# A change to a kernel

A Trainium2 kernel in Tile for eight cores. Each change is traced through the code before it is run; then its result is given, and at the end why.

## The inputs

From the reference program:

~~~python
D_MODEL = 1024
BATCH = 1
SEQ = 512
DEPTH = 2
HEAD_DIM = 64
BLK = 128
GRID_W = 64
WIN_HEADS = 4
WIN_KV_HEADS = 2
WINDOW = 128
MLA_HEADS = 4
MLA_Q_RANK = 256
MLA_KV_RANK = 128
MLA_NOPE = 64
MLA_ROPE = 32
MLA_V = 64
AX_HEADS = 4
AX_KV_HEADS = 2
DIFF_HEADS = 4
DIFF_QK = 32
DIFF_V = 64
A_COLS = (WIN_HEADS + 2 * WIN_KV_HEADS) * HEAD_DIM
B_COLS = MLA_Q_RANK + MLA_KV_RANK + MLA_ROPE
C_COLS = (AX_HEADS + 2 * AX_KV_HEADS) * HEAD_DIM
D_COLS = DIFF_HEADS * (4 * DIFF_QK + DIFF_V)
N_IN = A_COLS + B_COLS + C_COLS + D_COLS
D_MIX = WIN_HEADS * HEAD_DIM + MLA_HEADS * MLA_V + AX_HEADS * HEAD_DIM + DIFF_HEADS * DIFF_V
D_FF = 2816
ROPE_BASE = 10000.0
NORM_EPS = 1e-5
NEG_INF = -1e30
kernel_name = "hybrid_parallel_heads_deepnorm_encoder"
_drawn_inputs = setup_float32
def setup_float32(seed: int = 0) -> dict:
    key = jax.random.key(0)
    ks = jax.random.split(key, 20)
    f32 = jnp.float32
    beta = (8 * DEPTH) ** -0.25
    def nrm(k, shape, scale):
        return jax.random.normal(k, shape, f32) * scale
    return {
        "x": nrm(ks[0], (BATCH, SEQ, D_MODEL), 1.0),
        "w_in": nrm(ks[1], (DEPTH, D_MODEL, N_IN), D_MODEL ** -0.5),
        "win_sink": nrm(ks[2], (DEPTH, WIN_HEADS), 0.5),
        "mla_q_norm": 1.0 + nrm(ks[3], (DEPTH, MLA_Q_RANK), 0.02),
        "mla_w_uq": nrm(ks[4], (DEPTH, MLA_Q_RANK, MLA_HEADS * (MLA_NOPE + MLA_ROPE)), MLA_Q_RANK ** -0.5),
        "mla_kv_norm": 1.0 + nrm(ks[5], (DEPTH, MLA_KV_RANK), 0.02),
        "mla_w_ukv": nrm(ks[6], (DEPTH, MLA_KV_RANK, MLA_HEADS * (MLA_NOPE + MLA_V)), MLA_KV_RANK ** -0.5),
        "ax_q_norm": 1.0 + nrm(ks[7], (DEPTH, HEAD_DIM), 0.02),
        "ax_k_norm": 1.0 + nrm(ks[8], (DEPTH, HEAD_DIM), 0.02),
        "diff_lambda": nrm(ks[9], (DEPTH, 4, DIFF_QK), 0.1),
        "diff_subln": 1.0 + nrm(ks[10], (DEPTH, DIFF_V), 0.02),
        "w_out": nrm(ks[11], (DEPTH, D_MIX, D_MODEL), beta * D_MIX ** -0.5),
        "ffn_w_gu": nrm(ks[12], (DEPTH, 2, D_MODEL, 2 * D_FF), D_MODEL ** -0.5),
        "ffn_w_down": nrm(ks[13], (DEPTH, 2, D_FF, D_MODEL), beta * D_FF ** -0.5),
        "ln_g": 1.0 + nrm(ks[14], (DEPTH, 3, D_MODEL), 0.02),
        "ln_b": nrm(ks[15], (DEPTH, 3, D_MODEL), 0.02),
    }
def setup_float32(seed=0):
    import zlib
    import numpy as np
    out = dict(_drawn_inputs(seed))
    spreads = {}
    factors = {'win_sink': 8.0,
     'mla_q_norm': 8.0,
     'mla_kv_norm': 8.0,
     'ax_q_norm': 8.0,
     'ax_k_norm': 8.0,
     'diff_lambda': 4.214,
     'diff_subln': 8.0}
    for name, (base, spread) in spreads.items():
        noise = np.random.default_rng([zlib.crc32(name.encode()), seed]).standard_normal(out[name].shape)
        drawn = base * np.exp(spread * noise) if base else spread * noise
        out[name] = __import__('jax').numpy.asarray(drawn.astype(out[name].dtype))
    for name, factor in factors.items():
        out[name] = (out[name] * factor).astype(out[name].dtype)
    return out
def setup_inputs():
    return {k: jnp.asarray(v).astype(jnp.bfloat16) for k, v in setup_float32(0).items()}
~~~

## The kernel

This version passes the check below. Parts that the changes do not touch are left out, as marked.

~~~python
import math
import ml_dtypes
import numpy as np
import concourse.bass as bass
from concourse import mybir
F32 = mybir.dt.float32
F16 = mybir.dt.float16
BF16 = mybir.dt.bfloat16
ACT = mybir.ActivationFunctionType
OP = mybir.AluOpType
AX = mybir.AxisListType
NCORE = 8
GROUPS = [list(range(NCORE))]
S = 512
D = 1024
DFF = 2816
FF = DFF // NCORE
OWN = S // NCORE
NCH = 2
CT = OWN // NCH
CN = CT * NCORE
KT = D // 128
EPS = 1e-5
ALPHA = 4.0 ** 0.25
NPROJ = 2208
ROPE_BASE = 10000.0
FFM = [(0, 128), (128, 128), (256, 96)]
def input_shard_spec():
    ax = ("core_a", "core_b", "hbm")
    return {"x": (None, ax, None), "ffn_w_down": (None, None, ax, None)}
def _angles(pos, dim):
    inv = ROPE_BASE ** (-np.arange(0, dim, 2, dtype=np.float64) / dim)
    ang = pos.astype(np.float64)[:, None] * inv[None, :]
    return np.cos(ang), np.sin(ang)
def _host_tables():
    pos = np.arange(S)
# ... lines 37 to 39 left out
    dist_d = (-dist).astype(np.float16)
    dist_a = np.where(dist <= 128, -dist, -1e30).astype(ml_dtypes.bfloat16)
    c, s = _angles(pos, 32)
    mc = np.concatenate([c, c], 1)
    ms = np.concatenate([-s, s], 1)
    cr, sr = _angles(pos // 64, 32)
    cc, sc = _angles(pos % 64, 32)
    ac = np.concatenate([cr, cr, cc, cc], 1)
    as_ = np.concatenate([-sr, sr, -sc, sc], 1)
    rope = np.zeros((NCORE, 128, 4, OWN), np.float32)
    for r in range(NCORE):
        sl = slice(r * OWN, (r + 1) * OWN)
        rope[r, :, 0] = np.tile(mc[sl].T, (4, 1))
        rope[r, :, 1] = np.tile(ms[sl].T, (4, 1))
        rope[r, :, 2] = np.tile(ac[sl].T, (2, 1))
        rope[r, :, 3] = np.tile(as_[sl].T, (2, 1))
    rope = rope.reshape(NCORE * 128, 4 * OWN)
    eye = np.eye(128, dtype=np.float32)
    i64 = np.eye(64, dtype=np.float32)
    slopes = 2.0 ** (-(np.arange(8) + 1.0))
    f = np.zeros((128, 5, 128), np.float32)
    f[:, 0] = eye
    f[:, 1] = 0.5 * eye
    f[:, 2, 0:64] = np.concatenate([i64, i64], 0)
    f[:, 2] = 0.0
    for q in range(128):
        f[q, 2, (q // 64) * 32 + q % 32] = 1.0
    c16 = np.zeros((128, 3 + 4, 128), np.float32)
    c16[:, 0:3] = f[:, 0:3]
    for c in range(2):
        half = i64[:, 32 * c:32 * c + 32]
        for t in range(2):
            c16[0:64, 3 + 2 * c + t] = np.concatenate(
                [slopes[4 + 2 * t + hh] * half for hh in range(2) for _ in range(2)], 1)
    cb = np.zeros((128, 9, 128), np.float32)
    cb[:, 0] = eye
    cb[:, 1] = 1.0 / 1024
    cb[:, 2] = 1.0 / 256
    cb[:, 3] = 1.0 / 128
    cb[0:64, 4, 0:64] = 1.0 / 64
    cb[64:128, 4, 64:128] = 1.0 / 64
# ... lines 81 to 86 left out
    for h in range(4):
        for e in range(32):
            sel[h * 32 + e, h, 0, e] = sel[h * 32 + e, h, 0, 64 + e] = sel[h * 32 + e, h, 1, 32 + e] = 1.0
    return (dist_a, dist_d, rope, sel.reshape(128, -1).astype(np.float16),
            c16.reshape(128, -1).astype(np.float16),
            cb.reshape(128, -1).astype(ml_dtypes.bfloat16))
class Kern:
    def __init__(self, tc, ins, outs, es):
        self.tc, self.nc, self.ins, self.out = tc, tc.nc, ins, outs[0]
        nc = self.nc
        self.const = es(tc.sbuf_pool(name="const", bufs=1))
        self.wp = es(tc.sbuf_pool(name="weights", bufs=1))
        self.act = es(tc.sbuf_pool(name="acts", bufs=2))
        self.big = es(tc.psum_pool(name="pbig", bufs=6))
        self.small = es(tc.psum_pool(name="psmall", bufs=2))
        self.flip = 0
    def pbig(self):
        return self.big.tile([128, 512], F32, name="pb", tag="pb")
    def psmall(self):
        return self.small.tile([128, 512], F32, name="ps", tag="ps")
    def evac(self, out, in_):
        self.flip ^= 1
        if self.flip:
            self.nc.vector.tensor_copy(out, in_)
        else:
            self.nc.scalar.copy(out, in_)
    def exchange(self, dst, src, **kw):
        with self.tc.collective(replica_groups=GROUPS, shared_outs=[dst], sems=1) as cc:
            inc = cc.remote_dma_broadcast_einops(dst, src, remote_sem=cc.sems[0], **kw)
            cc.wait_inc(cc.sems[0], inc, acquire=[dst])
    def constants_a(self):
        nc = self.nc
        self.tabs = _host_tables()
        self.idb = self.const.tile([128, 128], BF16, name="idb")
        t = nc.inline_tensor(np.ascontiguousarray(self.tabs[5][:, 0:128]), name="tab_id")
        nc.scalar.dma_start(out=self.idb[:], in_=t[:, :])
        self.ident_b = self.idb
    def constants_b(self):
# ... lines 125 to 128 left out
        def load(dst, src):
            q.append(lambda: nc.sync.dma_start(out=dst, in_=src))
        self.cb = self.const.tile([128, 9, 128], BF16, name="cb")
        self.c16 = self.const.tile([128, 7, 128], F16, name="c16")
        self.tab_a = self.const.tile([64, 512], BF16, name="tab_a")
        self.tab_d = self.const.tile([64, 512], F16, name="tab_d")
        self.rope = self.const.tile([128, 4, OWN], F32, name="rope")
        self.sel = self.const.tile([128, 4, 2, 96], F16, name="sel")
        self.vec = vec = self.const.tile([128, 128], BF16, name="vec")
        self.row = row = self.const.tile([1, 264], BF16, name="row")
        nc.gpsimd.memset(vec[:], 0.0)
        load(vec[0:48, :], ins["ln_g"].rearrange("l i (k p) -> (l i k) p", p=128))
        load(vec[48:96, :], ins["ln_b"].rearrange("l i (k p) -> (l i k) p", p=128))
        load(vec[96:100, :], ins["mla_q_norm"].rearrange("l (k p) -> (l k) p", p=128))
        load(vec[100:102, :], ins["mla_kv_norm"][:, :])
        for r0, name in ((102, "ax_q_norm"), (104, "ax_k_norm"), (106, "diff_subln")):
            load(vec[r0:r0 + 2, :].rearrange("a (b d) -> a b d", b=2),
                 ins[name][:, :].unsqueeze(1).to_broadcast([2, 2, 64]))
        load(row[:, 0:8], ins["win_sink"].rearrange("l h -> (l h)").unsqueeze(0))
        load(row[:, 8:264], ins["diff_lambda"].rearrange("l a d -> (l a d)").unsqueeze(0))
        q[:] = q[2:] + q[:2]
        load(self.cb[:].rearrange("p a b -> p (a b)"), nc.inline_tensor(cb, name="tab_cb")[:, :])
        load(self.c16[:].rearrange("p a b -> p (a b)"), nc.inline_tensor(c16, name="tab_c16")[:, :])
        load(self.rope[:].rearrange("p a b -> p (a b)"), nc.inline_tensor(rope, name="tab_rope")[bass.ds(pid * 128, 128), :])
        load(self.tab_a[:], nc.inline_tensor(dist_a, name="tab_da")[bass.ds(pid * OWN, OWN), :])
        load(self.tab_d[:], nc.inline_tensor(dist_d, name="tab_dd")[bass.ds(pid * OWN, OWN), :])
        load(self.sel[:].rearrange("p a b c -> p (a b c)"), nc.inline_tensor(sel, name="tab_sel")[:, :])
        self.ident = self.c16[:, 0, :]
        self.ident_half = self.c16[:, 1, :]
        self.stack = self.c16[:, 2, 0:64]
        self.epsb = self.const.tile([128, 1], F32, name="epsb")
        nc.vector.memset(self.epsb[:], EPS)
    def constants_c(self):
        nc, ins = self.nc, self.ins
        vec = self.vec
        self.cf = self.const.tile([128, 3, 128], F16, name="cf")
        nc.vector.tensor_scalar(self.cf[:], self.cb[:, 2:5, :], 256.0, None, OP.mult)
        pv = self.small.tile([128, 128], BF16, name="pv", tag="ps")
        nc.tensor.transpose(pv[:], vec[:], self.ident_b)
        vb = self.const.tile([128, 128], BF16, name="vb")
        nc.vector.tensor_copy(vb[:], pv[:])
        vt = self.const.tile([128, 128], F32, name="vt")
        nc.vector.tensor_copy(vt[:], vb[:])
        self.vt, self.vb = vt, vb
    def constants_d(self):
        nc = self.nc
        vt, vb, row = self.vt, self.vb, self.row
        pr = self.psmall()
        nc.tensor.matmul(pr[:, 0:4], self.cb[:, 5, :], vb[:, 102:106], start=True, stop=True)
        vr = self.const.tile([128, 4], F32, name="vr")
        nc.vector.tensor_copy(vr[:], pr[:, 0:4])
        self.axt = []
        for l in range(2):
            a = self.const.tile([128, 4, OWN], F32, name=f"axt{l}")
            for j in range(2):
                gc = vt[:, 102 + 2 * j + l: 103 + 2 * j + l]
                gr = vr[:, 2 * j + l: 2 * j + l + 1]
                sc = 0.125 if j == 0 else 1.0
                nc.vector.tensor_scalar(a[:, 2 * j, :], self.rope[:, 2, :], gc, sc, OP.mult, OP.mult)
                nc.vector.tensor_scalar(a[:, 2 * j + 1, :], self.rope[:, 3, :], gr, sc, OP.mult, OP.mult)
            self.axt.append(a)
        pb = self.psmall()
        nc.tensor.matmul(pb[:, 0:264], self.cb[0:1, 8, :], row[:], start=True, stop=True)
        bc = self.const.tile([128, 264], F32, name="bc")
        nc.vector.tensor_copy(bc[:], pb[:, 0:264])
        sink = self.const.tile([128, 2], F32, name="sink")
# ... lines 195 to 197 left out
        nsink = self.const.tile([128, 2], F32, name="nsink")
        nc.vector.tensor_scalar(nsink[:], sink[:], -1.0, None, OP.mult)
        self.sink, self.nsink = sink, nsink
        lp = bc[:, 8:264].rearrange("p (l a b d) -> p l a b d", l=2, a=2, b=2)
        pr_ = self.const.tile([128, 2, 2, 32], F32, name="lamprod")
        nc.vector.tensor_tensor(pr_[:], lp[:, :, :, 0, :], lp[:, :, :, 1, :], OP.mult)
        ls = self.const.tile([128, 2, 2], F32, name="lamsum")
        nc.vector.tensor_reduce(out=ls[:], in_=pr_[:], axis=AX.X, op=OP.add)
        le = self.const.tile([128, 2, 2], F32, name="lamexp")
        nc.scalar.activation(le[:], ls[:], ACT.Exp)
        lamv = self.const.tile([128, 2], F32, name="lamv")
        sub = self.const.tile([128, 2], F32, name="sublng")
        nc.vector.tensor_tensor(lamv[:], le[:, :, 1], le[:, :, 0], OP.subtract)
        self.lam_init = [0.8 - 0.6 * math.exp(-0.3 * l) for l in range(2)]
        for l in range(2):
            nc.vector.tensor_scalar(lamv[:, l:l + 1], lamv[:, l:l + 1], -self.lam_init[l], None, OP.add)
            nc.vector.tensor_scalar(sub[:, l:l + 1], vt[:, 106 + l:107 + l], 1.0 - self.lam_init[l], None, OP.mult)
        nc.vector.memset(lamv[0:32, :], 1.0)
        nc.vector.memset(lamv[64:96, :], 1.0)
        self.lamv, self.sub = lamv, sub
    def evac_on(self, which, out, in_):
        if which:
            self.nc.scalar.copy(out, in_)
        else:
            self.nc.vector.tensor_copy(out, in_)
    def sync_dep(self, a, b):
        self.tc.add_manual_dep(
            a.ins, b.ins.name,
            mybir.DependencyInfo(mybir.DependencyClass.Sync, mybir.DependencyReason.DATA),
            reason="weight load window")
    def pump(self, n, marker=None, depth=3):
        sent = []
        for i in range(n):
            if not self.queue:
                return
            dma = self.queue.pop(0)()
            if marker is not None:
                self.sync_dep(dma, marker)
            if len(sent) >= depth and len(self.queue) < 10:
                self.sync_dep(dma, sent[-depth])
            sent.append(dma)
    def load_ffn(self, l, i):
        nc, ins = self.nc, self.ins
        gu = self.wp.tile([128, KT, 2, FF], BF16, name=f"gu{l}{i}", tag=f"gu{i}")
# ... lines 242 to 247 left out
        dn = self.wp.tile([128, 3, D], BF16, name=f"dn{l}{i}", tag=f"dn{i}")
        wd = ins["ffn_w_down"][l, i]
        q.append(lambda: nc.sync.dma_start(out=dn[:, 0:2, :], in_=wd[0:256, :].rearrange("(k p) n -> p k n", p=128)))
        q.append(lambda: nc.sync.dma_start(out=dn[0:96, 2, :], in_=wd[256:352, :]))
        return gu, dn
    def load_in(self, l):
        nc, ins = self.nc, self.ins
        q = self.queue
        w = {}
        w["uq"] = self.wp.tile([128, 2, 384], BF16, name=f"uq{l}", tag="uq")
        q.append(lambda: nc.sync.dma_start(out=w["uq"][:], in_=ins["mla_w_uq"][l].rearrange("(k p) n -> p k n", p=128)))
        w["ukv"] = self.wp.tile([128, 512], BF16, name=f"ukv{l}", tag="ukv")
        q.append(lambda: nc.sync.dma_start(out=w["ukv"][:], in_=ins["mla_w_ukv"][l]))
        w["in"] = self.wp.tile([128, KT, NPROJ], BF16, name=f"win{l}", tag="win")
        src = ins["w_in"][l].rearrange("(k p) n -> p k n", p=128)
        for k in range(KT):
            q.append(lambda k=k: nc.sync.dma_start(out=w["in"][:, k, :], in_=src[:, k, :]))
        return w
    def load_out(self, l):
        nc, ins = self.nc, self.ins
        wo = self.wp.tile([128, KT, D], BF16, name=f"wo{l}", tag="wo")
# ... lines 269 to 274 left out
        for base, kt in ((256, 2), (768, 6)):
            q.append(lambda base=base, kt=kt: nc.sync.dma_start(
                out=wo[:, kt:kt + 2, :], in_=so[base:base + 256, :].rearrange("(k p) n -> p k n", p=128)))
        return wo
    def prep_small(self, l, w):
        nc = self.nc
        uqr = self.wp.tile([128, 2, 4, 128], BF16, name=f"uqr{l}", tag="uqr")
        sv = w["uq"][:].rearrange("p k (h c) -> p k h c", c=96)
        for k in range(2):
            nc.gpsimd.tensor_copy(uqr[:, k, 0:2, :].rearrange("p a (i d) -> p (a i) d", i=2), sv[:, k, :, 0:64])
            nc.gpsimd.tensor_copy(uqr[:, k, 2, :].rearrange("p (h e) -> p h e", h=4), sv[:, k, :, 64:96])
            for h in range(2):
                nc.gpsimd.tensor_copy(
                    uqr[:, k, 3, :].rearrange("p (a h e) -> p a h e", h=2, e=16)[:, :, h, :],
                    sv[:, k, :, 64 + 16 * (1 - h): 80 + 16 * (1 - h)])
        w["uqr"] = uqr
        ukt = self.wp.tile([128, 2, 128], BF16, name=f"ukt{l}", tag="ukt")
        uk = self.wp.tile([128, 2, 128], BF16, name=f"uk{l}", tag="uk")
        uv = self.wp.tile([128, 256], BF16, name=f"uv{l}", tag="uv")
        kv = w["ukv"][:].rearrange("p (h c) -> p h c", c=128)
        nc.gpsimd.tensor_copy(uk[:].rearrange("p a (i d) -> p (a i) d", i=2), kv[:, :, 0:64])
        nc.gpsimd.tensor_copy(uv[:].rearrange("p (h d) -> p h d", h=4), kv[:, :, 64:128])
        w["ukt"], w["uv"], w["uk"] = ukt, uv, uk
    def prep_ukt(self, w):
        nc = self.nc
        for hp in range(2):
            pt = self.small.tile([128, 128], BF16, name="pt", tag="ps")
            nc.tensor.transpose(pt[:], w["uk"][:, hp, :], self.ident_b)
            nc.vector.tensor_copy(w["ukt"][:, hp, :], pt[:])
    def warm(self, n):
        ps = self.psmall()
        for _ in range(n):
            self.nc.tensor.matmul(ps[:], self.zero[:, 0:128], self.zero[:], start=True, stop=True)
    def prep_rot(self, l, w):
        nc = self.nc
        rot = self.rot
        sv = w["in"][:, :, 896:1312].rearrange("p k (a h e) -> p k a h e", h=2, e=16)
        dv = rot[:, :, 32:448].rearrange("p k (a h e) -> p k a h e", h=2, e=16)
        for k in range(KT):
            for h in range(2):
                nc.vector.tensor_copy(dv[:, k, :, h, :], sv[:, k, :, 1 - h, :])
        nc.vector.tensor_copy(rot[:, :, 0:32], w["in"][:, :, 896:928])
        w["rot"] = rot
    def start_x(self):
        nc = self.nc
        self.xn = self.act.tile([64, D], BF16, name="xn", tag="on0", bufs=1)
        nc.sync.dma_start(out=self.xn[:], in_=self.ins["x"][0])
    def start_x2(self):
        nc = self.nc
        self.X = self.new_x()
        pt = self.big.tile([128, KT, OWN], BF16, name="ptx", tag="pb")
# ... lines 326 to 331 left out
        for c in range(NCH):
            nc.vector.tensor_copy(self.X[c][:], pt[:, :, c * CT:(c + 1) * CT])
        return xs
    def new_xs(self, c):
        return self.act.tile([128, KT, CT], F16, name="xs", tag=f"xs{c}", bufs=1)
    def gather_x(self, c, xs):
        xg = self.act.tile([128, NCORE, KT * CT], F16, name="xg", tag=f"xg{c}", bufs=1)
        self.exchange(xg[:], xs[:].rearrange("p k t -> p (k t)"), repeat="R p f -> S p R f")
        return xg
    def new_x(self):
        return [self.act.tile([128, KT, CT], F32, name="X", tag=f"X{c}") for c in range(NCH)]
    def gu(self, xg, W, h, m, half=None, full=None):
        nc = self.nc
        m0, mn = FFM[m]
        xv = xg[:].rearrange("p r (k t) -> p r k t", k=KT)
        pgs = [self.pbig(), self.pbig()]
        for s in range(2):
            for k in range(KT):
                mm = nc.tensor.matmul(pgs[s][0:mn, 0:CN], W[0][:, k, s, m0:m0 + mn], xv[:, :, k, :],
                                      start=(k == 0), stop=(k == KT - 1))
                if s == 0 and k == 0:
                    self.gu_first = mm
            if s == 0:
                sl = self.act.tile([128, CN], F32, name="sl", tag="sl")
                mk = nc.scalar.activation(sl[0:mn], pgs[0][0:mn, 0:CN], ACT.Exp, scale=-1.0)
                nc.vector.tensor_scalar(sl[0:mn], sl[0:mn], 1e30, 1.0, OP.min, OP.add)
                nc.scalar.activation(sl[0:mn], sl[0:mn], ACT.Ln)
                nc.scalar.activation(sl[0:mn], sl[0:mn], ACT.Exp, scale=-1.0)
                nc.vector.tensor_tensor(sl[0:mn], sl[0:mn], pgs[0][0:mn, 0:CN], OP.mult)
                if half is not None:
                    half()
        if full is not None:
            full()
        nc.vector.tensor_tensor(h[0:mn, m, :], sl[0:mn], pgs[1][0:mn, 0:CN], OP.mult)
        return mk
    def down(self, W, h, ys, ahead=True, hooks={}):
        nc = self.nc
        pds = {}
        def part(mp, mm, kks):
            m = 2 * mp + mm
            for kk in kks:
                k0, kn = FFM[kk]
                nc.tensor.matmul(pds[mp][:, mm * CN:(mm + 1) * CN], W[1][0:kn, kk, m * 128:(m + 1) * 128],
                                 h[0:kn, kk, :], start=(kk == 0), stop=(kk == 2))
        for mp in range(4):
            pds[mp] = self.pbig()
            if ahead:
                part(mp, 0, (0, 1))
        for mp in range(4):
            part(mp, 0, (2,) if ahead else (0, 1, 2))
            part(mp, 1, (0, 1, 2))
            self.evac_on(mp % 2, ys[:, :, 2 * mp:2 * mp + 2, :].rearrange("p s m t -> p m s t"),
                         pds[mp][:].rearrange("p (m s t) -> p m s t", m=2, s=NCORE))
            for f in hooks.get(mp, ()):
                f()
    def scatter(self, ys):
        rv = self.act.tile([128, NCORE, KT * CT], F16, name="rv", tag="rv")
        self.exchange(rv[:], ys[:].rearrange("p s m t -> p s (m t)"), rearrange="R p S f -> S p R f")
        return rv
    def red(self, rv, c):
        p = self.psmall()
        for r in range(NCORE):
            self.nc.tensor.matmul(p[:, 0:KT * CT], self.ident_half, rv[:, r, :], start=(r == 0), stop=(r == NCORE - 1))
        return self.ln_begin(p[:, 0:KT * CT].rearrange("p (k t) -> p k t", k=KT), c)
    def ln_begin(self, y, c):
        nc, T = self.nc, CT
        z = self.act.tile([128, KT, T], F32, name="z", tag="z")
        nc.vector.scalar_tensor_tensor(z[:], self.X[c][:], ALPHA, y, OP.mult, OP.add)
        sb = self.act.tile([128, 2, KT, T], BF16, name="sb", tag="sb")
        nc.scalar.activation(sb[:, 1], z[:], ACT.Square)
        nc.vector.tensor_copy(sb[:, 0], z[:])
        return z, sb
    def ln_stats(self, st):
        nc, T = self.nc, CT
        z, sb = st
        ps = self.psmall()
        for k in range(KT):
            nc.tensor.matmul(ps[:, 0:2 * T], self.cb[:, 1, :], sb[:, :, k, :], start=(k == 0), stop=(k == KT - 1))
        return z, ps
    def ln_fin(self, st, c, l, i, Xn, out16, xl=None):
        nc, T = self.nc, CT
        z, ps = st
        sv = self.act.tile([128, 3, T], F32, name="st", tag="st")
        bt = lambda a: a.unsqueeze(1).to_broadcast([128, KT, T])
        li = (l * 3 + i) * KT
        bg = lambda o: self.vt[:, o + li:o + li + KT].unsqueeze(2).to_broadcast([128, KT, T])
        zc = self.act.tile([128, KT, T], F32, name="zc", tag="zc")
        nc.vector.tensor_copy(sv[:, 0, :], ps[:, 0:T])
        nc.vector.tensor_tensor(zc[:], z[:], bt(ps[:, 0:T]), OP.subtract)
        nc.vector.scalar_tensor_tensor(sv[:, 1, :], sv[:, 0, :], -1.0, sv[:, 0, :], OP.mult, OP.mult)
        nc.vector.tensor_tensor(sv[:, 1, :], ps[:, T:2 * T], sv[:, 1, :], OP.add)
        nc.vector.tensor_tensor(zc[:], zc[:], bg(0), OP.mult)
        self.rsqrt(sv[:, 2, :], sv[:, 1, :])
        nc.vector.tensor_tensor(zc[:], zc[:], bt(sv[:, 2, :]), OP.mult)
        nc.vector.tensor_tensor(out16, zc[:], bg(48), OP.add)
        def rest():
            if Xn is not None:
                nc.vector.tensor_tensor(Xn[c][:], zc[:], bg(48), OP.add)
            if xl is not None:
                nc.vector.tensor_tensor(xl, Xn[c][:], out16, OP.subtract)
        if Xn is not None:
            Xn[c] = self.act.tile([128, KT, CT], F32, name="X", tag=f"X{c}")
        return rest
    def rsqrt(self, y, v):
        self.nc.scalar.activation(y, v, ACT.Ln, bias=self.epsb[:, 0:1])
        self.nc.scalar.activation(y, y, ACT.Exp, scale=-0.5)
    def ffn_phase(self, l, i, xg, pumps, first, mid=None, hooks=None, late=None, early=False):
        nc = self.nc
        W = self.W[l, i]
        start = (l, i) == (0, 0)
        h = [self.act.tile([128, 3, CN], F16, name="h", tag="h") for _ in range(2)]
        ys = [self.act.tile([128, NCORE, KT, CT], F16, name="ys", tag="ys") for _ in range(2)]
        pm = iter(pumps)
        hooks = hooks or {}
        for m in range(3):
            hf, fl, af = hooks.get(m, (None, None, None))
            mk = self.gu(xg[0], W, h[0], m, hf, fl)
            self.pump(next(pm), self.gu_first if start else mk)
            if af is not None:
                af()
        if start:
            self.constants_c()
        self.down(W, h[0], ys[0])
        rv0 = self.scatter(ys[0])
        st = []
        def red_a():
            st.append(self.red(rv0, 0))
        rest = []
        def first_a():
            rest.append(first(self.ln_stats(st[0])))
        if start:
            self.constants_d()
        self.pump(next(pm), self.gu(xg[1], W, h[1], 0))
        if mid is not None:
            mid()
        if start:
            self.pump(next(pm), self.gu(xg[1], W, h[1], 1))
            self.pump(next(pm), self.gu(xg[1], W, h[1], 2))
            red_a()
        else:
            self.pump(next(pm), self.gu(xg[1], W, h[1], 1, None, red_a))
            if early:
                self.pump(next(pm), self.gu(xg[1], W, h[1], 2, first_a))
            else:
                ss = []
                self.pump(next(pm), self.gu(xg[1], W, h[1], 2, lambda: ss.append(self.ln_stats(st[0]))))
                rest.append(first(ss[0]))
            if rest[0]:
                rest[0]()
        dh = {}
        if start:
            dh[0] = [first_a, lambda: rest[0]()]
        if late is not None:
            dh[1] = [late]
        self.down(W, h[1], ys[1], not start, dh)
        return self.scatter(ys[1])
    def mid(self, l, w):
        self.prep_small(l, w)
        if l:
            self.prep_rot(l, w)
    def new_xh(self):
        m1 = self.m1
        return ([m1.tile([128, KT, CT], F16, name="xh", tag=f"xh{c}") for c in range(2)],
                [m1.tile([128, KT, CT], F16, name="xl", tag=f"xl{c}") for c in range(2)])
    def mixers(self, l, w, rv1, Xn, xh, xl):
        nc = self.nc
        T = OWN
        m1 = self.m1
        win = w["in"]
        xv = m1.tile([128, KT, T], F16, name="xv")
        C = [slice(0, CT), slice(CT, 2 * CT)]
        pK, pV, pB = self.pbig(), self.pbig(), self.pbig()
        pQ = [None, None]
        pQ2 = [None, None]
        B = {}
        def proj(p, slot, c, c0, w_, lo, o=None):
            n = KT * (2 if lo else 1)
            i = 0
            o = slot * T + c * CT if o is None else o
            for part in ((xh, xl) if lo else (xh,)):
                for k in range(KT):
                    nc.tensor.matmul(p[:, o:o + CT], w_[:, k, c0:c0 + 128], part[c][:, k, :],
                                     start=(i == 0), stop=(i == n - 1))
                    i += 1
        def proj_k1(c):
            for slot, c0 in enumerate((256, 1696, 1824)):
                proj(pK, slot, c, c0, win, False)
        def proj_k2(c, which=range(4)):
            ks = ((0, 768, win, True), (3, 1184, win, False), (4, 320, rot, False), (1, 0, rot, True))
            for slot, c0, ww, lo in (ks[i] for i in which):
                proj(pB, slot, c, c0, ww, lo)
        def proj_q1(c):
            pQ[c] = self.pbig()
            for slot, c0 in enumerate((0, 128, 1440, 1568)):
                proj(pQ[c], slot, c, c0, win, False, slot * CT)
        def proj_q2(c, part=range(6)):
            if pQ2[c] is None:
                pQ2[c] = self.pbig() if c else pQ[c]
            qs = ((4, 512, win, True), (5, 640, win, True), (6, 928, win, False), (7, 1056, win, False),
                  (8, 64, rot, False), (9, 192, rot, False))
            for slot, c0, ww, lo in (qs[i] for i in part):
                proj(pQ2[c], slot, c, c0, ww, lo, slot * CT)
        axt = self.axt[l]
        QN, QA, QC, QD = self.QN, self.QA, self.QC, self.QD
        scD = 32.0 ** -0.5
        sq_ = lambda c, a, b: pQ2[c][:, a * CT:b * CT]
        def scaled(n, out, in_, sc):
            nc.scalar.mul(out, in_, sc)
        def q_ad(c):
            n = 0
            for g in range(2):
                ps_ = slice(64 * g, 64 * g + 64)
                for i in range(2):
                    scaled(n, QA[c][ps_, g, i, :], pQ[c][64 * i:64 * i + 64, g * CT:(g + 1) * CT], 0.125)
                    n += 1
            for hh in range(2):
                for m in range(2):
                    ps_ = slice(64 * hh + 32 * m, 64 * hh + 32 * m + 32)
                    scaled(n, QD[c][ps_, :, hh, m, :], pQ[c][ps_, 2 * CT:4 * CT].rearrange("p (t q) -> p t q", t=2), scD)
                    n += 1
        def q_sq(c):
            sqq = m1.tile([128, 4, CT], F16, name="sqq", tag=f"sqq{c}")
            nc.scalar.activation(sqq[:].rearrange("p a t -> p (a t)"), sq_(c, 4, 8), ACT.Square, scale=1.0 / 16)
            cqs = m1.tile([128, 2, 2, CT], F16, name="cqs", tag=f"cqs{c}")
            for k in range(2):
                nc.scalar.mul(cqs[:, 0, k, :], sq_(c, 4 + k, 5 + k), self.vt[:, 96 + 2 * l + k:97 + 2 * l + k])
            B["sqq", c], B["cqs", c] = sqq, cqs
        def q_sq2(c):
            cqs = B["cqs", c]
            for k in range(2):
                g_ = self.vt[:, 96 + 2 * l + k:97 + 2 * l + k]
                nc.vector.scalar_tensor_tensor(cqs[:, 1, k, :], sq_(c, 4 + k, 5 + k), g_, cqs[:, 0, k, :], OP.mult, OP.subtract)
        def q_stats(c):
            sqq = B["sqq", c]
            ps = self.psmall()
            for k in range(2):
                nc.tensor.matmul(ps[:, 0:CT], self.cf[:, 0, :], sqq[:, k, :], start=(k == 0), stop=(k == 1))
            nc.tensor.matmul(ps[:, CT:3 * CT], self.cf[:, 2, :], sqq[:, 2:4, :], start=True, stop=True)
            rq = m1.tile([128, 3, CT], F32, name="rq", tag=f"rq{c}")
            self.rsqrt(rq[:].rearrange("p a t -> p (a t)"), ps[:, 0:3 * CT])
            B["rq", c] = rq
        def q_axial(c):
            c1 = m1.tile([128, 2, CT], F32, name="c1", tag=f"c1{c}")
            c2 = m1.tile([128, 2, CT], F32, name="c2", tag=f"c2{c}")
            b2 = lambda a: a[:, C[c]].unsqueeze(1).to_broadcast([128, 2, CT])
            v2 = lambda a: a.rearrange("p (i t) -> p i t", i=2)
            nc.vector.tensor_tensor(c1[:], v2(sq_(c, 6, 8)), b2(axt[:, 0, :]), OP.mult)
            nc.vector.tensor_tensor(c2[:], v2(sq_(c, 8, 10)), b2(axt[:, 1, :]), OP.mult)
            nc.vector.tensor_tensor(c1[:], c1[:], c2[:], OP.add)
            B["c1", c] = c1
        def q_axial2(c):
            c1, rq = B["c1", c], B["rq", c]
            for g in range(2):
                ps_ = slice(64 * g, 64 * g + 64)
                for i in range(2):
                    pi = slice(64 * i, 64 * i + 64)
                    nc.vector.tensor_tensor(QC[c][ps_, g, i, :], c1[pi, g, :], rq[pi, 1 + g, :], OP.mult)
        def q_up(c):
            cqs = B["cqs", c]
            pU = self.psmall()
            for slot in range(4):
                n = 0
                for part in range(2):
                    for k in range(2):
                        nc.tensor.matmul(pU[:, slot * CT:(slot + 1) * CT], w["uqr"][:, k, slot, :], cqs[:, part, k, :],
                                         start=(n == 0), stop=(n == 3))
                        n += 1
            B["pU", c] = pU
        def q_up2(c):
            rq, pU = B["rq", c], B["pU", c]
            scB = 96.0 ** -0.5
            qn = m1.tile([128, 2, CT], F32, name="qn", tag=f"qn{c}")
            nc.vector.scalar_tensor_tensor(qn[:], pU[:, 0:2 * CT].rearrange("p (a t) -> p a t", a=2), scB,
                                           rq[:, 0:1, :].to_broadcast([128, 2, CT]), OP.mult, OP.mult)
            qr = m1.tile([128, 3, CT], F32, name="qr", tag=f"qr{c}")
            nc.vector.tensor_tensor(qr[:, 0, :], pU[:, 2 * CT:3 * CT], self.rope[:, 0, C[c]], OP.mult)
            nc.vector.tensor_tensor(qr[:, 1, :], pU[:, 3 * CT:4 * CT], self.rope[:, 1, C[c]], OP.mult)
            nc.vector.tensor_tensor(qr[:, 0, :], qr[:, 0, :], qr[:, 1, :], OP.add)
            nc.vector.scalar_tensor_tensor(qr[:, 2, :], qr[:, 0, :], scB, rq[:, 0, :], OP.mult, OP.mult)
            B["qn", c], B["qr", c] = qn, qr
        def q_split(c):
            qn, qr = B["qn", c], B["qr", c]
            for i in range(2):
                ps_ = slice(64 * i, 64 * i + 64)
                nc.scalar.copy(QN[c][ps_, 0, :, i, :], qn[ps_])
            qrs = m1.tile([128, 2, CT], F16, name="qrs", tag=f"qrs{c}")
            nc.scalar.copy(qrs[:, 0, :], qr[:, 2, :])
            B["qrs", c] = qrs
        def q_split2(c):
            qn, qr, qrs = B["qn", c], B["qr", c], B["qrs", c]
            for i in range(2):
                ps_ = slice(64 * i, 64 * i + 64)
                nc.vector.tensor_tensor(QN[c][ps_, 1, :, i, :], qn[ps_], QN[c][ps_, 0, :, i, :], OP.subtract)
            nc.vector.tensor_tensor(qrs[:, 1, :], qr[:, 2, :], qrs[:, 0, :], OP.subtract)
        def q_absorb(c):
            pA = self.psmall()
            for hp in range(2):
                for part in range(2):
                    nc.tensor.matmul(pA[:, hp * 64:(hp + 1) * 64], w["ukt"][:, hp, :],
                                     QN[c][:, part, hp, :, :], start=(part == 0), stop=(part == 1))
            qrs = B["qrs", c]
            for h in range(4):
                for part in range(2):
                    nc.tensor.matmul(pA[0:96, 128 + h * CT:128 + (h + 1) * CT], self.sel[:, h, part, :], qrs[:, part, :],
                                     start=(part == 0), stop=(part == 1))
            B["pA", c] = pA
        def q_absorb1(c):
            pA = B["pA", c]
            QB = m1.tile([128, 2, 128], F16, name="QB", tag=f"QB{c}")
            nc.scalar.copy(QB[:, 0, :], pA[:, 0:128])
            QBr = m1.tile([96, 128], F16, name="QBr", tag=f"QBr{c}")
            nc.scalar.copy(QBr[:], pA[0:96, 128:256])
            B["QB", c], B["QBr", c] = QB, QBr
        def q_absorb2(c):
            QB = B["QB", c]
            nc.vector.tensor_tensor(QB[:, 1, :], B["pA", c][:, 0:128], QB[:, 0, :], OP.subtract)
        if l == 0:
            self.prep_rot(l, w)
        rot = w["rot"]
        sl = lambda p, a, b=None: p[:, a * T:(b or a + 1) * T]
        KS1 = m1.tile([128, 3, T], F16, name="KS1")
        KS2 = self.KS2
        VS = m1.tile([64, 512], F16, name="VS")
        sqk = m1.tile([128, 2, T], F16, name="sqk")
        KA1 = m1.tile([128, NCORE, 3 * T], F16, name="KA1")
        KA2 = m1.tile([128, NCORE, 4 * T], F16, name="KA2")
# ... lines 658 to 663 left out
        VA = m1.tile([128, 4, 512], F16, name="VA")
        OT = [m1.tile([128, 8, CT], F16, name="OT", tag=f"OT{c}") for c in range(2)]
        OD = [m1.tile([128, 2, CT], F32, name="OD", tag=f"OD{c}") for c in range(2)]
        pm = iter((1, 1, 1, 2, 2, 2, 1, 1, 1, 0))
        def scores(mms):
            s = self.pbig()
            for n, (lt, rh) in enumerate(mms):
                nc.tensor.matmul(s[:], lt, rh, start=(n == 0), stop=(n == len(mms) - 1))
            return s
        def softmax(s, sink=False):
            nm = self.act.tile([128, 4], F32, name="nm", tag="nm", bufs=4)
            nc.vector.tensor_reduce(out=nm[:, 0:1], in_=s[:], axis=AX.X, op=OP.max, negate=True)
            if sink:
                nc.vector.tensor_tensor(nm[:, 0:1], nm[:, 0:1], self.nsink[:, l:l + 1], OP.min)
            p = self.act.tile([128, 512], F16, name="p", tag="p", bufs=4)
            ex = nc.scalar.activation(p[:], s[:], ACT.Exp, bias=nm[:, 0:1], accum_out=nm[:, 1:2])
            self.pump(next(pm), ex)
            if sink:
                nc.scalar.activation(nm[:, 3:4], self.sink[:, l:l + 1], ACT.Exp, bias=nm[:, 0:1])
            return p, nm
        def diag(rl):
            dg = self.act.tile([128, 128], F16, name="dg", tag="dg", bufs=3)
            nc.vector.tensor_scalar(dg[:], self.ident, rl, None, OP.mult)
            return dg
# ... lines 688 to 700 left out
        def M(kind, c, t=0):
            B[kind, c, t] = softmax(B[kind, c, t], kind == "A")
        def G(kind, c, t=0):
            p, nm = B[kind, c, t]
            if kind == "A":
                nc.vector.tensor_tensor(nm[:, 1:2], nm[:, 1:2], nm[:, 3:4], OP.add)
            nc.vector.reciprocal(nm[:, 2:3], nm[:, 1:2])
            rl = nm[:, 2:3]
            if kind == "D":
                dg = self.act.tile([128, 64], F16, name="dgd", tag="dgd", bufs=3)
                nc.vector.tensor_scalar(dg[:], self.stack, rl, self.lamv[:, l:l + 1], OP.mult, OP.mult)
            else:
                dg = diag(rl)
            B[kind, c, t] = (p, dg)
        def P(kind, c, e):
            pt = self.pbig()
            if kind == "D":
                for t in range(2):
                    p, dg = B[kind, c, t]
                    for j in range(4):
                        o = t * 256 + j * 64
                        nc.tensor.matmul(pt[:, o:o + 64], p[:, j * 128:(j + 1) * 128], dg[:], start=True, stop=True)
            else:
                p, dg = B[kind, c, 0]
                for j in range(4):
                    nc.tensor.matmul(pt[:, j * 128:(j + 1) * 128], p[:, j * 128:(j + 1) * 128], dg[:], start=True, stop=True)
            PT = self.act.tile([128, 512], F16, name="PT", tag="PT", bufs=3)
            self.evac_on(e, PT[:], pt[:])
            B[kind, c, "PT"] = PT
        def O(kind, c):
            PT = B[kind, c, "PT"]
            o = self.psmall()
            if kind in "AC":
                vc, k0 = (0, 0) if kind == "A" else (128, 4)
                for j in range(4):
                    nc.tensor.matmul(o[:, 0:128], VA[:, j, vc:vc + 128], PT[:, j * 128:(j + 1) * 128], start=(j == 0), stop=(j == 3))
                for g in range(2):
                    ps_ = slice(64 * g, 64 * g + 64)
                    self.evac_on(0, OT[c][ps_, k0:k0 + 2, :], o[ps_, g * 64:g * 64 + 64].rearrange("p (i t) -> p i t", i=2))
                return
            for t in range(2):
                for j in range(4):
                    if kind == "D":
                        lt, rh = VA[:, j, 256 + 128 * t:384 + 128 * t], PT[:, t * 256 + j * 64:t * 256 + j * 64 + 64]
                    else:
                        lt, rh = B["VB"][:, j, t * 128:t * 128 + 128], PT[:, j * 128 + t * 64:j * 128 + t * 64 + 64]
                    nc.tensor.matmul(o[:, t * 64:t * 64 + 64], lt, rh, start=(j == 0), stop=(j == 3))
            ov = o[:, 0:128].rearrange("p (t i q) -> p t i q", t=2, i=2)
            for i in range(2):
                ps_ = slice(64 * i, 64 * i + 64)
                dst = OD[c][ps_, :, :] if kind == "D" else OT[c][ps_, 2:4, :]
                self.evac_on(0, dst, ov[ps_, :, i, :])
            if kind == "D":
                B["od", c] = True
                sqd = m1.tile([128, 2, CT], BF16, name="sqd", tag=f"sqd{c}")
                nc.scalar.activation(sqd[:], OD[c][:], ACT.Square)
                B["sqd", c] = sqd
        def subln(c):
            ps = self.psmall()
            nc.tensor.matmul(ps[:, 0:2 * CT], self.cb[:, 4, :], B["sqd", c][:], start=True, stop=True)
            rd = m1.tile([128, 2, CT], F32, name="rd", tag=f"rd{c}")
            self.rsqrt(rd[:].rearrange("p a t -> p (a t)"), ps[:, 0:2 * CT])
            B["rd", c] = rd
        def subln2(c):
            rd = B["rd", c]
            nc.vector.scalar_tensor_tensor(OT[c][:, 6:8, :], OD[c][:], self.sub[:, l:l + 1], rd[:], OP.mult, OP.mult)
        def v_ch():
            CH = m1.tile([128, 4, NCORE, 16], F16, name="CH")
            nc.gpsimd.tensor_copy(CH[:], kv2[:, 1])
            B["VB"] = m1.tile([128, 4, 256], F16, name="VB")
            B["CH"] = CH
        def v_mm():
            for jj in range(2):
                pv = self.pbig()
                for j in range(2):
                    nc.tensor.matmul(pv[:, j * 256:(j + 1) * 256], B["CH"][:, 2 * jj + j].rearrange("p r e -> p (r e)"), w["uv"][:], start=True, stop=True)
                B["pv", jj] = pv
        def v_ev(jj):
            self.evac_on(jj, B["VB"][:, 2 * jj:2 * jj + 2, :].rearrange("p a b -> p (a b)"), B["pv", jj][:])
        def wout(c):
            po = self.psmall()
            for m in range(KT):
                for k in range(8):
                    nc.tensor.matmul(po[:, m * CT:(m + 1) * CT], wo[:, k, m * 128:(m + 1) * 128], OT[c][:, k, :],
                                     start=(k == 0), stop=(k == 7))
            return self.ln_begin(po[:, 0:KT * CT].rearrange("p (m t) -> p m t", m=KT), c)
        def k_rope():
            kr = m1.tile([32, 3, T], F32, name="kr")
            nc.vector.tensor_tensor(kr[:, 0, :], pB[0:32, T:2 * T], self.rope[0:32, 0, :], OP.mult)
            nc.vector.tensor_tensor(kr[:, 1, :], pB[32:64, T:2 * T], self.rope[32:64, 1, :], OP.mult)
            nc.vector.tensor_tensor(kr[:, 2, :], kr[:, 0, :], kr[:, 1, :], OP.add)
            cc = m1.tile([128, 2, T], F32, name="ckc")
            nc.vector.tensor_tensor(cc[:, 0, :], sl(pB, 3), axt[:, 2, :], OP.mult)
            nc.vector.tensor_tensor(cc[:, 1, :], sl(pB, 4), axt[:, 3, :], OP.mult)
            nc.vector.tensor_tensor(cc[:, 0, :], cc[:, 0, :], cc[:, 1, :], OP.add)
            B["kr"], B["cc"] = kr, cc
        def k_stats():
            ps = self.psmall()
            nc.tensor.matmul(ps[:, 0:T], self.cf[:, 1, :], sqk[:, 0, :], start=True, stop=True)
            nc.tensor.matmul(ps[:, T:2 * T], self.cf[:, 2, :], sqk[:, 1, :], start=True, stop=True)
            B["rk"] = m1.tile([128, 2, T], F32, name="rk")
            self.rsqrt(B["rk"][:].rearrange("p a t -> p (a t)"), ps[:, 0:2 * T])
        def k_send():
            kr, cc, rk = B["kr"], B["cc"], B["rk"]
            ck = m1.tile([128, T], F32, name="ck")
            nc.vector.scalar_tensor_tensor(ck[:], sl(pB, 0), self.vt[:, 100 + l:101 + l], rk[:, 0, :], OP.mult, OP.mult)
            nc.scalar.copy(KS2[:, 1, :], ck[:])
            nc.scalar.copy(KS2[0:32, 3, :], kr[:, 2, :])
            nc.scalar.copy(KS2[32:64, 3, :], kr[:, 2, :])
            nc.vector.tensor_tensor(KS2[:, 0, :], cc[:, 0, :], rk[:, 1, :], OP.mult)
            nc.vector.tensor_tensor(KS2[:, 2, :], ck[:], KS2[:, 1, :], OP.subtract)
            krl = m1.tile([32, T], F16, name="krl")
# ... lines 813 to 819 left out
        self.prep_ukt(w)
        st = self.red(rv1, 1)
        proj_q2(0, (0, 1))
        st = self.ln_stats(st)
# ... lines 824 to 826 left out
        for c in range(2):
            nc.gpsimd.tensor_copy(xv[:, :, C[c]], xh[c][:])
        proj_k1(1)
        nc.scalar.copy(KS1[:].rearrange("p a t -> p (a t)"), sl(pK, 0, 3))
        self.exchange(KA1[:], KS1[:].rearrange("p a t -> p (a t)"), repeat="R p f -> S p R f")
        q_sq(0)
# ... lines 833 to 844 left out
        M("A", 0)
        nc.scalar.activation(sqk[:, 0, :], sl(pB, 0), ACT.Square, scale=1.0 / 16)
        nc.scalar.activation(sqk[:, 1, :], sl(pB, 3), ACT.Square, scale=1.0 / 16)
        M("D", 0, 0)
        k_stats()
# ... lines 850 to 858 left out
        N = len(tiles)
        F = lambda f, *a: (lambda: f(*a))
# ... lines 861 to 868 left out
        for n in range(1, N + 1):
            if 2 <= n and n + 1 < N:
                S(*tiles[n + 1])
            if 2 <= n < N:
                M(*tiles[n])
            if n >= 3 and not first(tiles[n - 3]):
                O(*tiles[n - 3][:2])
            for f in qdve.get(n, ()):
                f()
            if n > 1:
                G(*tiles[n - 1])
            if 2 <= n and not first(tiles[n - 2]):
                P(tiles[n - 2][0], tiles[n - 2][1], 1)
            for f in qpe.get(n, ()):
                f()
            for f in qact.get(n, ()):
                f()
        Xn = [None, None]
        xs = [self.new_xs(c) for c in range(2)]
        st0 = wout(0)
        P("B", 1, 1)
        O("C", 1)
        st0 = self.ln_stats(st0)
        rest = self.ln_fin(st0, 0, l, 1, Xn, xs[0][:])
        xg = [self.gather_x(0, xs[0]), None]
        O("B", 1)
        rest()
        st1 = wout(1)
        stt = []
        def mid_():
            stt.append(self.ln_stats(st1))
        def finish():
            self.ln_fin(stt[0], 1, l, 1, Xn, xs[1][:])()
            xg[1] = self.gather_x(1, xs[1])
            self.X = Xn
        return xg, {0: (mid_, finish, None)}
    def store(self, c, xb):
        nc = self.nc
        on = self.act.tile([CT, D], BF16, name="on", tag=f"on{c}", bufs=1)
        pt = self.big.tile([CT, D], BF16, name="pto", tag="pb")
        for k in range(KT):
            nc.tensor.transpose(pt[:, k * 128:(k + 1) * 128], xb[:, k, :], self.ident_b)
        for e in range(2):
            self.evac_on(e, on[:, e * 512:(e + 1) * 512], pt[:, e * 512:(e + 1) * 512])
        og = self.wp.tile([CT, NCORE, D], BF16, name="og", tag=("wo", "gu0")[c])
        self.exchange(og[:], on[:], repeat="R p f -> S p R f")
        o = self.out[0].rearrange("(r c p) n -> c p r n", r=NCORE, c=NCH)
        nc.sync.dma_start(out=o[c], in_=og[:])
    def run(self, es):
        nc = self.nc
        self.queue = []
        self.zero = self.const.tile([128, 512], BF16, name="zero")
# ... lines 921 to 926 left out
        self.pump(4)
        xs = self.start_x2()
        self.constants_b()
        self.pump(9)
        self.m1 = es(self.tc.sbuf_pool(name="mix", bufs=1))
        self.rot = self.wp.tile([128, KT, 512], BF16, name="rot")
        mk = lambda n, shape: [self.const.tile([128] + shape, F16, name=f"{n}{c}") for c in range(2)]
        self.QN = mk("QN", [2, 2, 2, CT])
        self.QA = mk("QA", [2, 2, CT])
        self.QC = mk("QC", [2, 2, CT])
        self.QD = mk("QD", [2, 2, 2, CT])
        self.KS2 = self.const.tile([128, 4, OWN], F16, name="KS2")
        nc.vector.memset(self.KS2[96:128, 3, :], 0.0)
        for t in self.QN + self.QA + self.QC + self.QD:
            nc.vector.memset(t[:], 0.0)
        nc.vector.memset(self.rot[:, :, 448:512], 0.0)
        ET = mybir.EngineType
        with self.tc.manual_schedule(engines={ET.PE, ET.Activation, ET.DVE}):
            nc.scalar.preload_act_table_set("natural_log_exp_and_others")
            self.warm(10)
            self.body(xs)
    def body(self, xs):
        xg = [self.gather_x(c, xs[c]) for c in range(2)]
        w = self.load_in(0)
        between = None
        for l in range(2):
            xh, xl = self.new_xh()
            Xn = [None, None]
            rv1 = self.ffn_phase(l, 0, xg, (99, 0, 0, 0, 0, 0) if l == 0 else (1, 1, 99, 0, 0, 0),
                                 lambda st: self.ln_fin(st, 0, l, 0, Xn, xh[0][:], xl[0][:]),
                                 mid=lambda: self.mid(l, w), hooks=between)
            xg, finish = self.mixers(l, w, rv1, Xn, xh, xl)
            if l == 0:
                w = self.load_in(1)
                Xf = [None, None]
                xs = [None, None]
                xg2 = [None, None]
                def first(st):
                    xs[0] = self.new_xs(0)
                    rest = self.ln_fin(st, 0, 0, 2, Xf, xs[0][:])
                    xg2[0] = self.gather_x(0, xs[0])
                    return rest
                rv1 = self.ffn_phase(l, 1, xg, (2, 1, 3, 2, 2, 2), first, hooks=finish, early=True)
                stB = [None]
                def b0(rv1=rv1):
                    stB[0] = self.red(rv1, 1)
                def b1():
                    stB[0] = self.ln_stats(stB[0])
                    xs[1] = self.new_xs(1)
                    self.ln_fin(stB[0], 1, 0, 2, Xf, xs[1][:])()
                    xg2[1] = self.gather_x(1, xs[1])
                    self.X = Xf
                between = {1: (b0, b1, None)}
                xg = xg2
            else:
                xb = [self.act.tile([128, KT, CT], BF16, name="xb", tag="xb") for _ in range(2)]
                rv1 = self.ffn_phase(l, 1, xg, (99, 0, 0, 0, 0, 0),
                                     lambda st: self.ln_fin(st, 0, 1, 2, None, xb[0][:]), hooks=finish,
                                     late=lambda: self.store(0, xb[0]))
                st = self.ln_stats(self.red(rv1, 1))
                self.ln_fin(st, 1, l, 2, None, xb[1][:])
                self.store(1, xb[1])
def kernel(tc, ins, outs):
    from contextlib import ExitStack
    with ExitStack() as stack:
        k = Kern(tc, ins, outs, stack.enter_context)
        k.run(stack.enter_context)
~~~

## The check

Each version is built for the chip and then run in the instruction-level simulator with its race detector on. The run must end, and the outputs must be finite and agree with the reference within bounds. A version can fail by a data race, a semaphore race, a deadlock, NaN or inf, wrong values, a read of memory that it has not written, or a refusal by the build. The simulator fills memory that was never written with NaN and refuses most reads of bytes that still belong to an earlier tile. Tile gives a tile its slot at its first write; tiles of one tag take their slots in the order in which the code first writes them, while other ready work may be reordered; a deadlock over slots is found when the kernel is built.

## Change 1, to the kernel above

~~~diff
--- before.py
+++ after.py
@@ -59,7 +59,7 @@
     slopes = 2.0 ** (-(np.arange(8) + 1.0))
     f = np.zeros((128, 5, 128), np.float32)
     f[:, 0] = eye
-    f[:, 1] = 0.5 * eye
+    f[:, 1] = 0.25 * eye
     f[:, 2, 0:64] = np.concatenate([i64, i64], 0)
     f[:, 2] = 0.0
     for q in range(128):
@@ -353,11 +353,8 @@
                     self.gu_first = mm
             if s == 0:
                 sl = self.act.tile([128, CN], F32, name="sl", tag="sl")
-                mk = nc.scalar.activation(sl[0:mn], pgs[0][0:mn, 0:CN], ACT.Exp, scale=-1.0)
-                nc.vector.tensor_scalar(sl[0:mn], sl[0:mn], 1e30, 1.0, OP.min, OP.add)
-                nc.scalar.activation(sl[0:mn], sl[0:mn], ACT.Ln)
-                nc.scalar.activation(sl[0:mn], sl[0:mn], ACT.Exp, scale=-1.0)
-                nc.vector.tensor_tensor(sl[0:mn], sl[0:mn], pgs[0][0:mn, 0:CN], OP.mult)
+                mk = nc.scalar.activation(sl[0:mn], pgs[0][0:mn, 0:CN], ACT.Tanh, scale=0.5)
+                nc.vector.scalar_tensor_tensor(sl[0:mn], sl[0:mn], 1.0, pgs[0][0:mn, 0:CN], OP.add, OP.mult)
                 if half is not None:
                     half()
         if full is not None:
@@ -421,7 +418,7 @@
         nc.vector.scalar_tensor_tensor(sv[:, 1, :], sv[:, 0, :], -1.0, sv[:, 0, :], OP.mult, OP.mult)
         nc.vector.tensor_tensor(sv[:, 1, :], ps[:, T:2 * T], sv[:, 1, :], OP.add)
         nc.vector.tensor_tensor(zc[:], zc[:], bg(0), OP.mult)
-        self.rsqrt(sv[:, 2, :], sv[:, 1, :])
+        nc.gpsimd.tensor_scalar(sv[:, 2, :], sv[:, 1, :], EPS, -0.5, OP.add, OP.pow)
         nc.vector.tensor_tensor(zc[:], zc[:], bt(sv[:, 2, :]), OP.mult)
         nc.vector.tensor_tensor(out16, zc[:], bg(48), OP.add)
         def rest():
@@ -478,13 +475,18 @@
                 rest.append(first(ss[0]))
             if rest[0]:
                 rest[0]()
+        if (i == 0):
+            nc.scalar.preload_act_table_set("natural_log_exp_and_others")
         dh = {}
         if start:
             dh[0] = [first_a, lambda: rest[0]()]
         if late is not None:
-            dh[1] = [late]
+            pass
         self.down(W, h[1], ys[1], not start, dh)
-        return self.scatter(ys[1])
+        rv1 = self.scatter(ys[1])
+        if late is not None:
+            late()
+        return rv1
     def mid(self, l, w):
         self.prep_small(l, w)
         if l:
@@ -887,6 +889,7 @@
         xs = [self.new_xs(c) for c in range(2)]
         st0 = wout(0)
         P("B", 1, 1)
+        nc.scalar.preload_act_table_set("exp_and_others")
         O("C", 1)
         st0 = self.ln_stats(st0)
         rest = self.ln_fin(st0, 0, l, 1, Xn, xs[0][:])
@@ -942,7 +945,7 @@
         nc.vector.memset(self.rot[:, :, 448:512], 0.0)
         ET = mybir.EngineType
         with self.tc.manual_schedule(engines={ET.PE, ET.Activation, ET.DVE}):
-            nc.scalar.preload_act_table_set("natural_log_exp_and_others")
+            nc.scalar.preload_act_table_set("exp_and_others")
             self.warm(10)
             self.body(xs)
     def body(self, xs):
~~~

### Trace

1. The hunks, in order.
 - `_host_tables`: `f[:, 1]` goes from 0.5 to 0.25 times identity. It reaches slice 1 of `c16`, [128, 7, 128] F16.
 - `gu`: five instructions on `sl` become a Tanh on ACT and one `scalar_tensor_tensor` on DVE. Touched: `sl` (F32, [128, 256], tag "sl") and `pgs[0]` (tag "pb").
 - `ln_fin`: `self.rsqrt` on ACT becomes a GpSimd `tensor_scalar` with add and pow on `sv` (tag "st", [128, 3, 32] F32).
 - `ffn_phase`: an ACT table preload when `i == 0`; `late` moves from hook `dh[1]` to after `scatter(ys[1])`.
 - `mixers`: a preload of "exp_and_others" after `P("B", 1, 1)`.
 - `run`: the first preload names "exp_and_others".

2. Arithmetic of `gu`. For gate g the old code computes exp(-g), adds 1, takes exp(-ln(.)) and multiplies by g, which is g*sigmoid(g). The new code computes t = tanh(0.5*g), then `(sl + 1.0) * pgs[0]` = g*(1+t). Since sigmoid(g) = (1 + tanh(g/2))/2, this is twice the old value. Is the factor of 2 removed? It passes linearly through `h`, the matmuls of `down`, and `ys`. In `red`, `self.ident_half` multiplies `rv[:, r, :]`; that is `self.c16[:, 1, :]`, loaded from `c16[:, 0:3] = f[:, 0:3]`. 2 * 0.25 equals 1 * 0.5, so the reduced `y` is unchanged. 0.25 is exact in F16.

3. Does another reader of slice 1 get halved by accident? `ident` is slice 0 and `stack` is slice 2. The printed uses of `ident_half` are its definition and `red`. All four FFN calls go through `gu` and `red`, for both chunks, so every producer of doubled values meets the 0.25. The lines left out of `_host_tables` are not printed; the shown assignment of slice 1 is the relevant one.

4. Can doubled F16 values overflow? `h` and `ys` are F16 with a limit near 65504. The gate and up weights have scale `D_MODEL ** -0.5` on layer-normalised inputs, or in phase (0,0) on `x`, drawn with scale 1.0, so g and u are of order one, with tails of several. `h` then has tails of tens, and `w_down` has scale 0.5 * 2816 ** -0.5, so `ys` stays at single digits. Doubling a floating-point number keeps relative rounding. There is ample room.

5. Legality of the new operands in `gu`. Tanh reads PSUM `pgs[0][0:mn, 0:256]` and writes SBUF. The DVE instruction has `sl` in SBUF and one PSUM tensor; the Trainium skill's PSUM page permits one PSUM tensor input on VectorE. Both inputs start at partition 0. For m = 0, 1, 2 the rows are 128, 128, 96, on every operand. The bank is read by ACT and then by DVE; DVE reads `sl`, which Tanh writes, so the data dependency itself orders the two PSUM reads. `mk` remains an ACT instruction for `pump`.

6. Which activation table is active at each function? At the start "exp_and_others" is preloaded; the skill's ScalarE page lists tanh beside exp in that set, with cheap functions as filler in every set.
 - Phase (0,0): six Tanh, `Square` and copies, and `constants_d` with its Exp (part of that function is left out). The last `gu` of chunk 1 precedes the `i == 0` preload in both branches, so no Tanh follows the switch in that phase.
 - `mixers`: `rsqrt` uses Ln and Exp in `q_stats`, `k_stats`, `subln`; the softmax uses Exp. The active set holds both exp and ln.
 - After `P("B", 1, 1)` the set returns to exp. What follows is `O("C", 1)`, `O("B", 1)`, `wout` and `ln_fin`; these use copies, Square and DVE work.

7. Does any Ln remain on ACT while the exp set is active? `ln_fin` was a caller of `rsqrt` in the FFN phases and now has none. `subln(c)` is called from schedule lists partly left out, but these are run by the `for n` loop, which ends before the preload. The phase with `i == 1` then runs wholly on the exp set; phase (1,0) starts on it and switches after its last `gu`. Every Tanh, Ln and Exp printed therefore finds its function.

8. The GpSimd power. `nc.gpsimd.tensor_scalar(sv[:, 2, :], sv[:, 1, :], EPS, -0.5, OP.add, OP.pow)` gives (v + 1e-5)^(-0.5), what `rsqrt` computed with bias `epsb` and scale -0.5. Does GpSimd touch PSUM here? `sv` comes from `self.act`, an SBUF pool; the PSUM statistics `ps` are read only by the DVE lines above. So the rule that GpSimd has no PSUM access is met. Shapes are [128, 32] on both sides. The Trainium skill does not say how precise pow is on this engine; F32 error would be far below the bf16 statistics.

9. Who writes `sv[:, 1, :]` before the read? DVE writes it by `scalar_tensor_tensor` and then `tensor_tensor`. DVE then reads `sv[:, 2, :]` in `zc * bt(...)`. These are cross-engine dependencies on tile accesses, so Tile places the waits in both directions. `sv` has two slots of tag "st" and a later `ln_fin` rewrites a slot only after its accessors. No unordered access results.

10. Could the new DVE-on-GpSimd wait close a cycle? GpSimd is not in `engines={ET.PE, ET.Activation, ET.DVE}`, so its order is Tile's. The other printed `nc.gpsimd` calls are those of `prep_small` (waits on the `uq` and `ukv` loads and old slots), the `xv` copies (wait on `xh`, written by `ln_fin`), and `CH` (waits on gathered keys). In phase (0,0), `mid` is called after `gu(xg[1], W, h[1], 0)`, and the pow of chunk 0 comes later, in `dh[0]`. The `prep_small` inputs come from the loads pumped with 99 at m = 0. None of them waits for that pow. The `xv` and `CH` copies follow the pow by data. In phase (1,0), `uqr` slots wait on reads in the earlier mixers. Each wait points backward in program order, so no cycle.

11. The moved store. In phase (1,1), `early` is false, so `rest.append(first(ss[0]))` writes `xb[0]` before `down(h[1])`. Then `scatter(ys[1])` and `late()` run. Does `store(0, xb[0])` have a PSUM slot? `down` takes four "pb" tiles, all evacuated by mp = 3 earlier on ACT and DVE; `pto` is 1024 bf16 = 2048 bytes, one bank, from six slots. `on0` last held `xn`, read at the start. `og` uses tag "wo", whose tile `wo1` was last read in `wout(1)` of layer 1. It is 8*1024*2 = 16 KiB per partition, equal to `wo`.

12. Does the store hold up the last reduction, or wait for it? Its transposes read `xb[0]` and `ident_b`, neither depending on `rv1`. `rv1` is returned, and the caller's `self.red(rv1, 1)` comes after in PE order. Both exchanges appear in one program order on all eight cores, and the scatter does not need the store's exchange. The hook dict for this call is empty, which `hooks.get(mp, ())` accepts.

13. Forecast. No fault follows from the printed lines. The riskiest new access is the GpSimd read and write of `sv` between two DVE instructions; it is closed by the tile dependencies on `sv[:, 1, :]` and `sv[:, 2, :]`, both in SBUF. The scale change is closed by `self.ident_half` in `red`. Residual doubt lies in whether the builder takes pow on GpSimd and in the unprinted lines. The version is expected to pass.

Verdict before the run: it passes the check (chance of passing: 88 in 100).

### Result

The version was refused by the build.

~~~text
AssertionError: tensor_scalar on nc.gpsimd: op0=add and op1=pow must each be one of bypass, add, subtract, mult, max, min, is_equal, is_gt, is_ge, is_le, is_lt, the Pool engine's TENSOR_SCALAR op set (neuron-cc: NCC_IXCG966 "Instruction engine check failed (Pool)"; a bit-vector op pair is a Vector-engine-only form there, NCC_IBIR766). not_equal and the bit-vector ops run on nc.vector.tensor_scalar; divide, pow, mod and abs_max on neither engine's tensor_scalar
~~~

## Trying a fix

The message refuses a `tensor_scalar` on `nc.gpsimd` with op0=add and op1=pow: pow is outside the Pool engine's TENSOR_SCALAR op set, and neither engine's `tensor_scalar` takes it. The only such line printed is the one the change put in `ln_fin`, `nc.gpsimd.tensor_scalar(sv[:, 2, :], sv[:, 1, :], EPS, -0.5, OP.add, OP.pow)`. Moving it to `nc.vector` would be refused as well. A repair has to supply (v + EPS)^(-0.5) from accepted operations. Restoring `self.rsqrt` would bring Ln back among the Tanh calls that run with "exp_and_others" preloaded. Newton steps on DVE keep Ln out: y becomes y*(1.5 - 0.5*v*y*y), started at 4/(4 + v), which never exceeds v^(-0.5). Slice 0 of `sv` is free once the variance is formed and can hold the temporary.

~~~diff
--- before.py
+++ after.py
@@ -419,5 +419,12 @@
         nc.vector.tensor_tensor(sv[:, 1, :], ps[:, T:2 * T], sv[:, 1, :], OP.add)
         nc.vector.tensor_tensor(zc[:], zc[:], bg(0), OP.mult)
-        nc.gpsimd.tensor_scalar(sv[:, 2, :], sv[:, 1, :], EPS, -0.5, OP.add, OP.pow)
+        nc.vector.tensor_scalar(sv[:, 1, :], sv[:, 1, :], EPS, None, OP.add)
+        nc.vector.tensor_scalar(sv[:, 0, :], sv[:, 1, :], 4.0, None, OP.add)
+        nc.vector.reciprocal(sv[:, 2, :], sv[:, 0, :])
+        nc.vector.tensor_scalar(sv[:, 2, :], sv[:, 2, :], 4.0, None, OP.mult)
+        for _ in range(8):
+            nc.vector.scalar_tensor_tensor(sv[:, 0, :], sv[:, 2, :], -0.5, sv[:, 2, :], OP.mult, OP.mult)
+            nc.vector.tensor_tensor(sv[:, 0, :], sv[:, 0, :], sv[:, 1, :], OP.mult)
+            nc.vector.scalar_tensor_tensor(sv[:, 2, :], sv[:, 0, :], 1.5, sv[:, 2, :], OP.add, OP.mult)
         nc.vector.tensor_tensor(zc[:], zc[:], bt(sv[:, 2, :]), OP.mult)
         nc.vector.tensor_tensor(out16, zc[:], bg(48), OP.add)
~~~

Every new operation has a DVE form already used in the kernel, so the refusal should go. With y*sqrt(v) = r, a step maps r to r*(1.5 - 0.5*r*r). At v = 400, or at 0.04, r starts near 0.198 and reaches 1 within rounding after eight steps. Variances here should lie well inside that range. No tile or PSUM slot is added. The remaining risk is a fault hidden behind the refusal, in the table preloads or the moved store. Chance of passing: 85 in 100.

The patched version passed the check.

The run confirms that the accepted DVE operations remove the refusal and that no hidden fault shows in the check; the patched version was not run on a chip. The patch cures the fault, keeping the Tanh path and keeping Ln out of `ln_fin`. It gives up the Pool placement: one Pool instruction becomes 28 on DVE. It also gives up accuracy far below a variance of 0.04 and far above 400; near EPS eight steps do not converge. The stated variance range was not measured.

## Why change 1 failed

An op is legal per engine and per instruction form, a rule that here comes from the build's message alone. Shapes, memories and ordering play no part: the operands are [128, 32] F32 slices of an SBUF tile. Before the change `self.rsqrt` formed the power through Ln and Exp on ACT, so no `tensor_scalar` had to carry it.

On a chip. The build refuses this version, so no program exists and nothing reaches a chip.

The trace in hindsight. Step 8 went wrong. It confirmed that `sv` lies in SBUF and that the shapes agree, and then asked about the precision of pow, taking for granted that the engine has that op in `tensor_scalar`. Step 13 named "whether the builder takes pow on GpSimd" as residual doubt, yet the forecast still gave 88 for a pass. The printed kernel offered a warning: its `tensor_scalar` calls before the change pass only add, mult and min, and none is issued on GpSimd. That is a hint and no proof.

Step 6 holds on the point that matters for the mixers: `mixers` runs after the `i == 0` preload of its own layer, so the set preloaded there has both exp and ln. Step 10 has a smaller slip: its list of the other printed `nc.gpsimd` calls leaves out `nc.gpsimd.memset(vec[:], 0.0)` in `constants_b`. That memset comes before every pow in the code and reads nothing that a pow writes, so the finding of no cycle is not affected. The doubling argument of steps 2 to 4 agrees with the patched version, which keeps 0.25 and passes.

To carry over. When a change moves arithmetic to another engine, check each op of the instruction against the op set of that engine and that instruction form before checking shapes, memories and order.
